# A change to a kernel

A Trainium2 kernel in Tile. Each change is traced through the code before it is run; then its result is given, and at the end why.

## The inputs

From the reference program:

~~~python
D_MODEL = 1024
BATCH = 1
SEQ = 256
DEPTH = 1
DEC_BATCH = 1
DEC_SEQ = 2048
PAST_LEN = 128
CONV_WIDTH = D_MODEL // 2
CONV_GROUPS = 8
CONV_TAPS = 3
N_HEADS = 8
QK_NOPE_DIM = 64
QK_ROPE_DIM = 32
V_HEAD_DIM = 64
ATTN_WIDTH = N_HEADS * V_HEAD_DIM
Q_LORA_RANK = 384
KV_LORA_RANK = 256
MIX_WIDTH = CONV_WIDTH + ATTN_WIDTH
ROPE_THETA = 10000.0
Q_BLOCK = 128
NORM_EPS = 1e-6
SPLIT_SIZES = (CONV_WIDTH, CONV_WIDTH, CONV_WIDTH, CONV_WIDTH,
               Q_LORA_RANK, KV_LORA_RANK, QK_ROPE_DIM, ATTN_WIDTH)
IN_WIDTH = 4 * CONV_WIDTH + Q_LORA_RANK + KV_LORA_RANK + QK_ROPE_DIM + ATTN_WIDTH
kernel_name = "hymba_shortconv_mla_sandwich_encoder"
_drawn_inputs = setup_inputs
def setup_inputs(seed: int = 0) -> dict:
    key = jax.random.key(seed)
    ks = jax.random.split(key, 12)
    f32 = jnp.float32
    nrm = lambda k, shp, scale: (jax.random.normal(k, shp, f32) * scale)
    return {
        "x_prompt": nrm(ks[0], (BATCH, SEQ, D_MODEL), 1.0),
        "x_sample": nrm(ks[1], (DEC_BATCH, DEC_SEQ, D_MODEL), 1.0),
        "norm_pre": 1.0 + nrm(ks[2], (DEPTH, D_MODEL), 0.02),
        "w_in": nrm(ks[3], (DEPTH, D_MODEL, IN_WIDTH), D_MODEL ** -0.5),
        "conv_w": nrm(ks[4], (DEPTH, CONV_TAPS, CONV_WIDTH), CONV_TAPS ** -0.5),
        "q_norm": 1.0 + nrm(ks[5], (DEPTH, Q_LORA_RANK), 0.02),
        "w_uq": nrm(ks[6], (DEPTH, Q_LORA_RANK, N_HEADS * (QK_NOPE_DIM + QK_ROPE_DIM)), Q_LORA_RANK ** -0.5),
        "kv_norm": 1.0 + nrm(ks[7], (DEPTH, KV_LORA_RANK), 0.02),
        "w_ukv": nrm(ks[8], (DEPTH, KV_LORA_RANK, N_HEADS * (QK_NOPE_DIM + V_HEAD_DIM)), KV_LORA_RANK ** -0.5),
        "w_out": nrm(ks[9], (DEPTH, MIX_WIDTH, D_MODEL), MIX_WIDTH ** -0.5),
        "norm_post": 1.0 + nrm(ks[10], (DEPTH, D_MODEL), 0.02),
    }
def setup_inputs(seed=0):
    import zlib
    import numpy as np
    out = dict(_drawn_inputs(seed))
    spreads = {}
    factors = {'q_norm': 8.0, 'kv_norm': 8.0, 'norm_post': 4.123}
    for name, (base, spread) in spreads.items():
        noise = np.random.default_rng([zlib.crc32(name.encode()), seed]).standard_normal(out[name].shape)
        drawn = base * np.exp(spread * noise) if base else spread * noise
        out[name] = __import__('jax').numpy.asarray(drawn.astype(out[name].dtype))
    for name, factor in factors.items():
        out[name] = (out[name] * factor).astype(out[name].dtype)
    return out
~~~

## The kernel

This version passes the check below.

~~~python
from contextlib import ExitStack
import numpy as np
import concourse.bass as bass
import concourse.tile as tile
from concourse import mybir
from concourse.masks import make_identity
from concourse._compat import with_exitstack
F32 = mybir.dt.float32
F32R = mybir.dt.float32r
BF16 = mybir.dt.bfloat16
AF = mybir.ActivationFunctionType
ALU = mybir.AluOpType
AX = mybir.AxisListType
PSUM = bass.MemoryType.PSUM
DRAM = bass.MemoryType.DRAM
P = 128
D = 1024
TS = 2048
TP = 256
T = TS + TP
H = 8
NOPE = 64
ROPE = 32
DQK = NOPE + ROPE
DV = 64
QL = 384
KL = 256
LW = QL + KL + ROPE
CW = 512
EPS = 1e-6
CH = 384
NCH = T // CH
HALF = 3 * CH
SWAP = [(i + 16) % 32 for i in range(32)]
SCALE = float(1.0 / np.sqrt(DQK))
class Ctx:
    pass
def f(ap):
    return ap.bitcast(F32)
def split(nc, hi, lo, src):
    nc.scalar.activation(hi, src, AF.Copy)
    nc.vector.tensor_tensor(lo, src, f(hi), op=ALU.subtract)
def mm3(nc, out, terms):
    n = len(terms)
    for i, (sh, sl, mh, ml) in enumerate(terms):
        nc.tensor.matmul(out, sh, mh, start=(i == 0), stop=False)
        nc.tensor.matmul(out, sh, ml, start=False, stop=False)
        nc.tensor.matmul(out, sl, mh, start=False, stop=(i == n - 1))
def rstd(g, pool, ssq, n, name):
    nc = g.nc
    r = pool.tile([P, 1], F32, tag="rstd", bufs=8, name=name)
    nc.gpsimd.tensor_scalar(r, ssq, 1.0 / n, EPS, op0=ALU.mult, op1=ALU.add)
    nc.gpsimd.tensor_tensor(r, r, g.mhalf, op=ALU.pow)
    return r
def phase1(g, x, w_e, w_lat, npre, qn, kvn, convw):
    nc, tc = g.nc, g.tc
    with ExitStack() as ctx:
        pw = ctx.enter_context(tc.tile_pool(name="p1w", bufs=1))
        pb = ctx.enter_context(tc.tile_pool(name="p1b", bufs=2))
        ps = ctx.enter_context(tc.tile_pool(name="p1ps", bufs=2, space=PSUM))
        g_pre = pw.tile([P, D], F32, name="g_pre")
        g_q = pw.tile([P, QL], F32, name="g_q")
        g_kv = pw.tile([P, KL], F32, name="g_kv")
        cw = pw.tile([P, 4, 3], F32, name="cw")
        wl_hi = pw.tile([P, 8, LW], F32R, name="wl_hi")
        wl_lo = pw.tile([P, 8, LW], F32R, name="wl_lo")
        cu = pw.tile([P, HALF + 4], F32, name="cu")
        gt = pw.tile([P, HALF + 1], F32, name="gt")
        carry = pw.tile([P, 4, 3], F32, name="carry")
        hdn = {}
        xns = {}
        stage = {}
        def load_x(i):
            xt = pb.tile([P, D], F32, tag="xt", bufs=2, name=f"xt{i}")
            nc.sync.dma_start(xt, x[i * P : (i + 1) * P, :])
            ssq = pb.tile([P, 1], F32, tag="ssq", bufs=8, name=f"ssq{i}")
            junk = pb.tile([P, D], BF16, tag="junk", bufs=1, name=f"junk{i}")
            nc.scalar.activation(junk, xt, AF.Square, accum_out=ssq)
            r = rstd(g, pb, ssq, D, f"rx{i}")
            nc.vector.scalar_tensor_tensor(xt, xt, r, g_pre, op0=ALU.mult, op1=ALU.mult)
            xns[i] = xt
        def turn_x(i):
            c, t = divmod(i, 3)
            if t == 0:
                hdn[c] = (
                    pb.tile([P, 8, CH], F32R, tag="hdn_hi", bufs=3, name=f"hdn_hi{c}"),
                    pb.tile([P, 8, CH], F32R, tag="hdn_lo", bufs=3, name=f"hdn_lo{c}"),
                )
            hi, lo = hdn[c]
            xt = xns.pop(i)
            for b in range(2):
                tp = ps.tile([P, 4, P], F32, tag="tp", name=f"tp{i}_{b}")
                for k in range(4):
                    kt = 4 * b + k
                    nc.tensor.transpose(tp[:, k, :], xt[:, kt * P : (kt + 1) * P], g.ident)
                dst = (slice(None), slice(4 * b, 4 * b + 4), slice(t * P, (t + 1) * P))
                split(nc, hi[dst], lo[dst], tp)
        def latents(i):
            c, t = divmod(i, 3)
            hi, lo = hdn[c]
            sl = slice(t * P, (t + 1) * P)
            pq = ps.tile([P, QL], F32, tag="mm", bufs=4, name=f"pq{i}")
            pk = ps.tile([P, KL + ROPE], F32, tag="mm", bufs=4, name=f"pk{i}")
            for o, w in ((pq, slice(0, QL)), (pk, slice(QL, LW))):
                mm3(nc, o, [(hi[:, k, sl], lo[:, k, sl], wl_hi[:, k, w], wl_lo[:, k, w]) for k in range(8)])
            sq = pb.tile([P, 2], F32, tag="ssq2", bufs=4, name=f"sq{i}")
            junk = pb.tile([P, D], BF16, tag="junk", bufs=1, name=f"junkl{i}")
            nc.scalar.activation(junk[:, :QL], pq, AF.Square, accum_out=sq[:, 0:1])
            nc.scalar.activation(junk[:, :KL], pk[:, :KL], AF.Square, accum_out=sq[:, 1:2])
            rq = rstd(g, pb, sq[:, 0:1], QL, f"rq{i}")
            rk = rstd(g, pb, sq[:, 1:2], KL, f"rk{i}")
            ln = pb.tile([P, LW], F32, tag="ln", bufs=2, name=f"ln{i}")
            nc.vector.scalar_tensor_tensor(ln[:, :QL], pq, rq, g_q, op0=ALU.mult, op1=ALU.mult)
            nc.vector.scalar_tensor_tensor(ln[:, QL : QL + KL], pk[:, :KL], rk, g_kv, op0=ALU.mult, op1=ALU.mult)
            nc.scalar.activation(ln[:, QL + KL :], pk[:, KL:], AF.Copy)
            return ln
        def turn_latents(i, ln):
            c, t = divmod(i, 3)
            if t == 0:
                stage[c] = (
                    pb.tile([P, 5, CH], F32, tag="lt", bufs=1, name=f"lt{c}"),
                    pb.tile([ROPE, CH], F32, tag="kpt", bufs=1, name=f"kpt{c}"),
                )
            lt, kp = stage[c]
            sl = slice(t * P, (t + 1) * P)
            ta = ps.tile([P, 3, P], F32, tag="tl", name=f"ta{i}")
            tb = ps.tile([P, 3, P], F32, tag="tl", name=f"tb{i}")
            for k in range(5):
                o = ta[:, k, :] if k < 3 else tb[:, k - 3, :]
                nc.tensor.transpose(o, ln[:, k * P : (k + 1) * P], g.ident)
            nc.tensor.transpose(tb[:ROPE, 2, :], ln[:, QL + KL :], g.ident)
            nc.scalar.activation(lt[:, 0:3, sl], ta, AF.Copy)
            nc.vector.tensor_copy(lt[:, 3:5, sl], tb[:, 0:2, :])
            nc.scalar.activation(kp[:, sl], tb[:ROPE, 2, :], AF.Copy)
            if t == 2:
                tok = slice(c * CH, (c + 1) * CH)
                nc.sync.dma_start(g.lat[:, :, tok], lt)
                nc.sync.dma_start(g.kpe[:, tok], kp)
        wq = []
        def load_w(e, ident):
            w = pb.tile([P, 8, P], F32, tag="w32", bufs=2, name=f"w{ident}")
            nc.sync.dma_start(w, w_e[e])
            hi = pb.tile([P, 8, P], F32R, tag="w_hi", bufs=2, name=f"whi{ident}")
            lo = pb.tile([P, 8, P], F32R, tag="w_lo", bufs=2, name=f"wlo{ident}")
            nc.scalar.activation(hi, w, AF.Copy)
            nc.gpsimd.tensor_tensor(lo, w, f(hi), op=ALU.subtract)
            wq.append((hi, lo))
        seq = [(hf, j, e) for hf in range(2) for j in range(5) for e in range(4)]
        def etile(n):
            hf, j, e = seq[n]
            whi, wlo = wq.pop(0)
            base = 0 if hf == 0 else 1
            for ci in range(3):
                c = 3 * hf + ci
                hi, lo = hdn[c]
                o = ps.tile([P, CH], F32, tag="mm", bufs=4, name=f"o{n}_{ci}")
                mm3(nc, o, [(whi[:, k, :], wlo[:, k, :], hi[:, k, :], lo[:, k, :]) for k in range(8)])
                col = 1 + base + ci * CH
                gcol = base + ci * CH
                if j == 4:
                    za = pb.tile([P, CH], F32, tag="t1", bufs=2, name=f"za{n}_{ci}")
                    nc.scalar.activation(za, o, AF.Silu)
                    nc.sync.dma_start(g.gate[e * P : (e + 1) * P, c * CH : (c + 1) * CH], za)
                    continue
                parts = [(0, CH, col)]
                if c == 5:
                    cut = TS - 5 * CH
                    parts = [(0, cut, col), (cut, CH, col + 1)]
                for a, b, at in parts:
                    cs = cu[:, at + a : at + b]
                    if e == 0:
                        nc.scalar.activation(cs, o[:, a:b], AF.Copy)
                    elif e == 1:
                        nc.vector.tensor_tensor(cs, o[:, a:b], cs, op=ALU.mult)
                gs = gt[:, gcol : gcol + CH]
                if e == 2:
                    nc.scalar.activation(gs, o, AF.Copy)
                elif e == 3:
                    z = pb.tile([P, CH], F32, tag="t1", bufs=2, name=f"z{n}_{ci}")
                    nc.scalar.activation(z, o, AF.Silu)
                    nc.gpsimd.tensor_tensor(gs, gs, z, op=ALU.mult)
                    conv(hf, j, ci)
        def edge(hf, j, before):
            if before:
                if hf == 0:
                    nc.gpsimd.memset(cu[:, 0:1], 0.0)
                else:
                    nc.gpsimd.tensor_copy(cu[:, 0:2], carry[:, j, 0:2])
                    nc.gpsimd.tensor_copy(gt[:, 0:1], carry[:, j, 2:3])
                    nc.gpsimd.memset(cu[:, 2 + TS - HALF : 3 + TS - HALF], 0.0)
                    nc.gpsimd.memset(cu[:, HALF + 3 : HALF + 4], 0.0)
            elif hf == 0:
                nc.gpsimd.tensor_copy(carry[:, j, 0:2], cu[:, HALF - 1 : HALF + 1])
                nc.gpsimd.tensor_copy(carry[:, j, 2:3], gt[:, HALF - 1 : HALF])
        def conv(hf, j, ci):
            c = 3 * hf + ci
            lo_t = c * CH - 1 if c else 0
            hi_t = (c + 1) * CH - 1 if c < 5 else T
            spans = [(lo_t, hi_t)]
            if c == 5:
                spans = [(lo_t, TS), (TS, T)]
            y = pb.tile([P, CH + 1], F32, tag="cy", bufs=2, name=f"cy{hf}_{j}_{ci}")
            for a, b in spans:
                base = a - hf * HALF + (1 if hf == 0 else 2) + (1 if a >= TS else 0)
                n = b - a
                ys = y[:, a - lo_t : b - lo_t]
                nc.scalar.activation(ys, cu[:, base - 1 : base - 1 + n], AF.Copy, scale=cw[:, j, 0:1])
                nc.vector.scalar_tensor_tensor(ys, cu[:, base : base + n], cw[:, j, 1:2], ys, op0=ALU.mult, op1=ALU.add)
                nc.vector.scalar_tensor_tensor(ys, cu[:, base + 1 : base + 1 + n], cw[:, j, 2:3], ys, op0=ALU.mult, op1=ALU.add)
                gb = a - hf * HALF + (0 if hf == 0 else 1)
                nc.gpsimd.tensor_tensor(ys, ys, gt[:, gb : gb + n], op=ALU.mult)
            nc.sync.dma_start(g.mix[j * P : (j + 1) * P, lo_t:hi_t], y[:, : hi_t - lo_t])
        load_x_done = 0
        nc.sync.dma_start(g_pre, npre)
        load_x(0)
        for k in range(8):
            wt = pb.tile([P, LW], F32, tag="wl32", bufs=2, name=f"wl{k}")
            nc.sync.dma_start(wt, w_lat[:, k, :])
            nc.vector.tensor_copy(wl_hi[:, k, :], wt)
            nc.gpsimd.tensor_tensor(wl_lo[:, k, :], wt, f(wl_hi[:, k, :]), op=ALU.subtract)
        nc.sync.dma_start(g_q, qn)
        nc.sync.dma_start(g_kv, kvn)
        nc.sync.dma_start(cw, convw)
        n = 0
        for hf in range(2):
            tiles = list(range(9 * hf, 9 * hf + 9))
            if hf == 0:
                turn_x(0)
            pend = None
            for i in tiles:
                if i + 1 < 9 * hf + 9:
                    load_x(i + 1)
                    turn_x(i + 1)
                ln = latents(i)
                if pend is not None:
                    turn_latents(*pend)
                pend = (i, ln)
            load_w(seq[20 * hf][1] * 4 + seq[20 * hf][2], f"{n}")
            for j in range(5):
                if j < 4:
                    edge(hf, j, True)
                for e in range(4):
                    if n + 1 < 20 * (hf + 1):
                        _, j2, e2 = seq[n + 1]
                        load_w(4 * j2 + e2, f"{n + 1}")
                    if pend is not None:
                        etile(n)
                        turn_latents(*pend)
                        pend = None
                    else:
                        etile(n)
                    n += 1
                if j < 4:
                    edge(hf, j, False)
            if hf == 0:
                load_x(9)
                turn_x(9)
def phase2(g, w_uq, w_uk, w_uv, cosT, sinT):
    nc, tc = g.nc, g.tc
    with ExitStack() as ctx:
        pw = ctx.enter_context(tc.tile_pool(name="p2w", bufs=1))
        pb = ctx.enter_context(tc.tile_pool(name="p2b", bufs=2))
        ps = ctx.enter_context(tc.tile_pool(name="p2ps", bufs=6, space=PSUM))
        ws = {}
        for name, src, kt, n in (("uq", w_uq, 3, 768), ("uk", w_uk, 2, 512), ("uv", w_uv, 2, 512)):
            hi = pw.tile([P, kt, n], F32R, name=f"{name}_hi")
            lo = pw.tile([P, kt, n], F32R, name=f"{name}_lo")
            for k in range(kt):
                wt = pb.tile([P, 768], F32, tag="w32", bufs=2, name=f"{name}{k}")
                nc.sync.dma_start(wt[:, :n], src[:, k, :])
                split(nc, hi[:, k, :], lo[:, k, :], wt[:, :n])
            ws[name] = (hi, lo)
        cs = pw.tile([P, TS], F32, name="cs")
        sn = pw.tile([P, TS], F32, name="sn")
        nc.sync.dma_start(cs, cosT)
        nc.sync.dma_start(sn, sinT)
        chunks = [(i * 512, 512) for i in range(4)] + [(TS, TP)]
        def rope(dst, src, sh_src, pos, n, rows, name):
            t = pb.tile([P, 512], F32, tag="rs", bufs=2, name=f"rs_{name}")
            nc.vector.stream_shuffle(t[:rows, :n], sh_src, SWAP)
            nc.gpsimd.tensor_tensor(t[:rows, :n], t[:rows, :n], sn[:rows, pos : pos + n], op=ALU.mult)
            nc.vector.tensor_tensor(dst, src, cs[:rows, pos : pos + n], op=ALU.mult)
            nc.gpsimd.tensor_tensor(dst, dst, t[:rows, :n], op=ALU.add)
        kp = pw.tile([ROPE, T], F32, name="kp")
        kr = pw.tile([ROPE, T], F32, name="kr")
        kh = pw.tile([ROPE, T], F32R, name="kh")
        kl = pw.tile([ROPE, T], F32R, name="kl")
        nc.sync.dma_start(kp, g.kpe)
        for at, n in chunks:
            sl = slice(at, at + n)
            rope(kr[:, sl], kp[:, sl], kp[:, sl], at % TS, n, ROPE, f"k{at}")
        split(nc, kh, kl, kr)
        nc.sync.dma_start(g.kp[0], f(kh))
        nc.sync.dma_start(g.kp[1], f(kl))
        for ci, (at, n) in enumerate(chunks):
            tok = slice(at, at + n)
            lt = pb.tile([P, 5, 512], F32, tag="lt", name=f"lt{ci}")
            lh = pb.tile([P, 5, 512], F32R, tag="lh", name=f"lh{ci}")
            ll = pb.tile([P, 5, 512], F32R, tag="ll", name=f"ll{ci}")
            nc.sync.dma_start(lt[:, :, :n], g.lat[:, :, tok])
            nc.scalar.activation(lh[:, :, :n], lt[:, :, :n], AF.Copy)
            nc.gpsimd.tensor_tensor(ll[:, :, :n], lt[:, :, :n], f(lh[:, :, :n]), op=ALU.subtract)
            def put(o, dst, rows, heads, d0, name):
                sh = pb.tile([P, 512], F32R, tag="sh", bufs=3, name=f"sh_{name}")
                sl = pb.tile([P, 512], F32R, tag="sl", bufs=3, name=f"sl_{name}")
                split(nc, sh[:, :n], sl[:, :n], o)
                for w, s in ((0, sh), (1, sl)):
                    nc.sync.dma_start(dst[w, heads, d0 : d0 + rows, tok], f(s[:, :n]))
            for m in range(6):
                o = ps.tile([P, 512], F32, tag="o", name=f"q{ci}_{m}")
                hi, lo = ws["uq"]
                msl = slice(m * P, (m + 1) * P)
                mm3(nc, o[:, :n], [(hi[:, k, msl], lo[:, k, msl], lh[:, k, :n], ll[:, k, :n]) for k in range(3)])
                if m < 4:
                    put(o[:, :n], g.q, NOPE, slice(2 * m, 2 * m + 2), 0, f"q{ci}_{m}")
                else:
                    r = pb.tile([P, 512], F32, tag="rp", bufs=2, name=f"rp{ci}_{m}")
                    rope(r[:, :n], o[:, :n], o[:, :n], at % TS, n, P, f"q{ci}_{m}")
                    put(r[:, :n], g.q, ROPE, slice(4 * (m - 4), 4 * (m - 4) + 4), NOPE, f"q{ci}_{m}")
            for m in range(4):
                o = ps.tile([P, 512], F32, tag="o", name=f"k{ci}_{m}")
                hi, lo = ws["uk"]
                msl = slice(m * P, (m + 1) * P)
                mm3(nc, o[:, :n], [(hi[:, k, msl], lo[:, k, msl], lh[:, 3 + k, :n], ll[:, 3 + k, :n]) for k in range(2)])
                put(o[:, :n], g.k, NOPE, slice(2 * m, 2 * m + 2), 0, f"k{ci}_{m}")
            for m in range(n // P):
                o = ps.tile([P, 512], F32, tag="o", name=f"v{ci}_{m}")
                hi, lo = ws["uv"]
                msl = slice(m * P, (m + 1) * P)
                mm3(nc, o, [(lh[:, 3 + k, msl], ll[:, 3 + k, msl], hi[:, k, :], lo[:, k, :]) for k in range(2)])
                sv = pb.tile([P, H, 2 * DV], F32R, tag="sv", bufs=2, name=f"sv{ci}_{m}")
                ov = o.rearrange("p (h d) -> p h d", h=H)
                split(nc, sv[:, :, :DV], sv[:, :, DV:], ov)
                nc.sync.dma_start(g.v[at + m * P : at + (m + 1) * P], f(sv))
def phase3(g):
    nc, tc = g.nc, g.tc
    with ExitStack() as ctx:
        ph = ctx.enter_context(tc.tile_pool(name="p3h", bufs=2))
        pb = ctx.enter_context(tc.tile_pool(name="p3b", bufs=2))
        pss = ctx.enter_context(tc.tile_pool(name="p3s", bufs=4, space=PSUM))
        pst = ctx.enter_context(tc.tile_pool(name="p3t", bufs=3, space=PSUM))
        pso = ctx.enter_context(tc.tile_pool(name="p3o", bufs=1, space=PSUM))
        NT = T // P
        def load_head(h):
            t = Ctx()
            t.h = h
            t.q = [ph.tile([DQK, T], F32R, tag=f"q{w}", name=f"q{w}_{h}") for w in range(2)]
            t.k = [ph.tile([DQK, T], F32R, tag=f"k{w}", name=f"k{w}_{h}") for w in range(2)]
            t.v = ph.tile([P, NT, 2 * DV], F32R, tag="v", name=f"v_{h}")
            t.gate = ph.tile([DV, T], F32, tag="gate", bufs=1, name=f"gate_{h}")
            for w in range(2):
                nc.sync.dma_start(f(t.k[w][:NOPE]), g.k[w, h])
                nc.sync.dma_start(f(t.k[w][NOPE:]), g.kp[w])
                nc.sync.dma_start(f(t.q[w]), g.q[w, h])
            nc.sync.dma_start(f(t.v), g.v[:, h, :].rearrange("(n p) d -> p n d", p=P))
            nc.sync.dma_start(t.gate, g.gate[h * DV : (h + 1) * DV, :])
            return t
        units = []
        for h in range(H):
            for u in range(TS // P):
                units.append((h, u * P, 0, TS))
            for u in range(TP // P):
                units.append((h, TS + u * P, TS, TP))
        heads = {}
        probs = {}
        turned = {}
        cur = {}
        def score_quarter(n, b):
            h, q0, k0, nk = units[n]
            t = heads[h]
            qs = slice(q0, q0 + P)
            if b == 0:
                mx = pb.tile([P, 4], F32, tag="mx", bufs=4, name=f"mx{n}")
                cur[n] = (mx, [])
            mx, tiles = cur[n]
            w = min(512, nk)
            tiles.append(pss.tile([P, 512], F32, tag="s", name=f"s{n}_{b}"))
            s = tiles[-1][:, :w]
            ks = slice(k0 + b * w, k0 + (b + 1) * w)
            mm3(nc, s, [(t.q[0][:, qs], t.q[1][:, qs], t.k[0][:, ks], t.k[1][:, ks])])
            nc.vector.reduce_max(mx[:, b : b + 1], s, axis=AX.X)
            if b == quarters(n) - 1:
                sm = pb.tile([P, 12], F32, tag="sm", bufs=4, name=f"sm{n}")
                nc.vector.tensor_scalar(sm[:, 0 : b + 1], mx[:, 0 : b + 1], -SCALE, None, op0=ALU.mult, op1=ALU.min, accum_out=sm[:, 4:5])
                probs[n] = pb.tile([P, TS], F32, tag="p", bufs=3, name=f"p{n}")
                cur[n] = (sm, tiles)
        def exponent(n, b):
            h, q0, k0, nk = units[n]
            sm, tiles = cur[n]
            nq = quarters(n)
            w = min(512, nk)
            p = probs[n]
            nc.scalar.activation(p[:, b * w : (b + 1) * w], tiles[b][:, :w], AF.Exp, bias=sm[:, 4:5], scale=SCALE, accum_out=sm[:, 5 + b : 6 + b])
            if b < nq - 1:
                return
            del cur[n]
            def normal():
                if nq > 1:
                    nc.vector.tensor_reduce(sm[:, 9:10], sm[:, 5 : 5 + nq], axis=AX.X, op=ALU.add)
                nc.vector.reciprocal(sm[:, 10:11], sm[:, 9:10] if nq > 1 else sm[:, 5:6])
                for a in range(0, nk, 1024):
                    ws = slice(a, min(a + 1024, nk))
                    nc.gpsimd.tensor_scalar(p[:, ws], p[:, ws], sm[:, 10:11], 1.0, op0=ALU.mult, op1=ALU.mult)
            later.append((2, normal))
        def turn_quarter(n, b):
            h, q0, k0, nk = units[n]
            u = n % 2
            kts = min(4, nk // P)
            if u == 0:
                turned[n, b] = [
                    pb.tile([P, 4, 2 * P], F32R, tag=f"pt{w}", bufs=7, name=f"pt{w}_{n}_{b}") for w in range(2)
                ]
            hi, lo = turned[n - u, b]
            tp = pst.tile([P, 4, P], F32, tag="t", name=f"t{n}_{b}")
            p = probs[n]
            for k in range(kts):
                nc.tensor.transpose(tp[:, k, :], p[:, (4 * b + k) * P : (4 * b + k + 1) * P], g.ident)
            dst = (slice(None), slice(0, kts), slice(u * P, (u + 1) * P))
            nc.scalar.activation(hi[dst], tp[:, :kts, :], AF.Copy)
            return lambda: nc.vector.tensor_tensor(lo[dst], tp[:, :kts, :], f(hi[dst]), op=ALU.subtract)
        acc = {}
        later = []
        def values(n, b):
            h, q0, k0, nk = units[n]
            t = heads[h]
            nq = max(1, nk // 512)
            kts = min(4, nk // P)
            if b == 0:
                acc[n] = pso.tile([P, 2 * P], F32, tag="o", name=f"o{n}")
            o = acc[n]
            for k in range(kts):
                vt = t.v[:, k0 // P + 4 * b + k, :]
                for w in range(2):
                    nc.tensor.matmul(o, vt, turned[n, b][w][:, k, :], start=(b == 0 and k == 0 and w == 0), stop=(b == nq - 1 and k == kts - 1 and w == 1))
            del turned[n, b]
            if b == nq - 1:
                return finish(n)
        def finish(n):
            h, q0, k0, nk = units[n]
            t = heads[h]
            o = acc.pop(n)
            top = pb.tile([DV, 2 * P], F32, tag="top", bufs=2, name=f"top{n}")
            nc.scalar.activation(top, o[DV:, :], AF.Copy)
            def rest():
                res = pb.tile([DV, 2 * P], F32, tag="res", bufs=2, name=f"res{n}")
                nc.vector.tensor_tensor(res, o[:DV, :], top, op=ALU.add)
                nc.gpsimd.tensor_tensor(res, res, t.gate[:, q0 : q0 + 2 * P], op=ALU.mult)
                nc.sync.dma_start(g.mix[CW + h * DV : CW + (h + 1) * DV, q0 : q0 + 2 * P], res)
            later.append((1, rest))
        def quarters(n):
            return max(1, units[n][3] // 512)
        heads[0] = load_head(0)
        NU = len(units)
        ctx.enter_context(tc.manual_schedule(engines={mybir.EngineType.PE, mybir.EngineType.DVE, mybir.EngineType.Activation}))
        for n in range(NU + 6):
            if n < NU and n % 18 == 4 and units[n][0] + 1 < H:
                heads[units[n][0] + 1] = load_head(units[n][0] + 1)
            t = n - 2
            v0 = t - 1 if t % 2 else t - 2
            todo, later[:] = list(later), []
            nq = quarters(n) if n < NU else 0
            ns = quarters(t) if 0 <= t < NU else 0
            def due(at):
                for a, fn in todo:
                    if a == at:
                        fn()
            vq = []
            if 0 <= v0 < NU:
                m = quarters(v0)
                vq = list(range(m // 2) if t % 2 else range(m // 2, m))
            lows = []
            if nq:
                score_quarter(n, 0)
            due(1)
            if ns:
                lows.append(turn_quarter(t, 0))
            if nq > 1:
                score_quarter(n, 1)
            due(2)
            for b in range(2, nq):
                score_quarter(n, b)
            for b in range(1, 4):
                if b < ns:
                    lows.append(turn_quarter(t, b))
                while lows:
                    lows.pop(0)()
                if b >= 2 and vq:
                    values(v0, vq.pop(0))
                if b - 1 < nq:
                    exponent(n, b - 1)
            for b in range(3, nq):
                exponent(n, b)
def phase4(g, x, w_out, npost, y):
    nc, tc = g.nc, g.tc
    with ExitStack() as ctx:
        pw = ctx.enter_context(tc.tile_pool(name="p4w", bufs=1))
        pb = ctx.enter_context(tc.tile_pool(name="p4b", bufs=2))
        ps = ctx.enter_context(tc.tile_pool(name="p4ps", bufs=4, space=PSUM))
        hi = pw.tile([P, 8, D], F32R, name="wo_hi")
        lo = pw.tile([P, 8, D], F32R, name="wo_lo")
        for k in range(8):
            wt = pb.tile([P, D], F32, tag="w32", bufs=3, name=f"wo{k}")
            nc.sync.dma_start(wt, w_out[:, k, :])
            split(nc, hi[:, k, :], lo[:, k, :], wt)
        g_post = pw.tile([P, D], F32, name="g_post")
        nc.sync.dma_start(g_post, npost)
        mix = g.mix.rearrange("(k p) t -> p k t", p=P)
        for i in range(T // P):
            sl = slice(i * P, (i + 1) * P)
            m = pb.tile([P, 8, P], F32, tag="m", bufs=3, name=f"m{i}")
            mh = pb.tile([P, 8, P], F32R, tag="mh", name=f"mh{i}")
            ml = pb.tile([P, 8, P], F32R, tag="ml", name=f"ml{i}")
            xt = pb.tile([P, D], F32, tag="xt", bufs=3, name=f"xr{i}")
            nc.sync.dma_start(m, mix[:, :, sl])
            nc.sync.dma_start(xt, x[sl, :])
            nc.scalar.activation(mh, m, AF.Copy)
            nc.gpsimd.tensor_tensor(ml, m, f(mh), op=ALU.subtract)
            o = ps.tile([P, D], F32, tag="o", name=f"o{i}")
            for b in range(2):
                w = slice(b * 512, (b + 1) * 512)
                mm3(nc, o[:, w], [(mh[:, k, :], ml[:, k, :], hi[:, k, w], lo[:, k, w]) for k in range(8)])
            ssq = pb.tile([P, 1], F32, tag="ssq", bufs=4, name=f"ssqo{i}")
            junk = pb.tile([P, D], BF16, tag="junk", bufs=1, name=f"junko{i}")
            nc.scalar.activation(junk, o, AF.Square, accum_out=ssq)
            r = rstd(g, pb, ssq, D, f"ro{i}")
            yt = pb.tile([P, D], F32, tag="yt", name=f"yt{i}")
            nc.vector.scalar_tensor_tensor(yt, o, r, g_post, op0=ALU.mult, op1=ALU.mult)
            nc.vector.tensor_tensor(yt, yt, xt, op=ALU.add)
            nc.sync.dma_start(y[sl, :], yt)
@with_exitstack
def tile_encoder(ctx, tc, x, w_e, w_lat, w_uq, w_uk, w_uv, w_out, convw, npre, qn, kvn, npost, cosT, sinT, y, debug=None):
    nc = tc.nc
    g = Ctx()
    g.nc, g.tc = nc, tc
    dram = ctx.enter_context(tc.tile_pool(name="scratch", bufs=1, space=DRAM))
    cpool = ctx.enter_context(tc.tile_pool(name="const", bufs=1))
    g.lat = dram.tile([P, 5, T], F32, name="lat_s")
    g.kpe = dram.tile([ROPE, T], F32, name="kpe_s")
    g.gate = dram.tile([CW, T], F32, name="gate_s")
    g.mix = dram.tile([D, T], F32, name="mix_s")
    g.q = dram.tile([2, H, DQK, T], F32, name="q_s")
    g.k = dram.tile([2, H, NOPE, T], F32, name="k_s")
    g.kp = dram.tile([2, ROPE, T], F32, name="kp_s")
    g.v = dram.tile([T, H, 2 * DV], F32, name="v_s")
    g.ident = cpool.tile([P, P], F32, name="ident")
    make_identity(nc, g.ident)
    g.mhalf = cpool.tile([P, 1], F32, name="mhalf")
    nc.gpsimd.memset(g.mhalf, -0.5)
    stop = debug[0] if debug else 4
    phase1(g, x, w_e, w_lat, npre, qn, kvn, convw)
    if stop >= 2:
        phase2(g, w_uq, w_uk, w_uv, cosT, sinT)
    if stop >= 3:
        phase3(g)
    if stop >= 4:
        phase4(g, x, w_out, npost, y)
    if debug:
        for name, ap in debug[1].items():
            n = min(ap.shape[0], getattr(g, name).shape[0])
            nc.sync.dma_start(ap[:n], getattr(g, name)[:n])
def _layout(i):
    c = np.ascontiguousarray
    w = {}
    w["x"] = np.concatenate([i["x_sample"][0], i["x_prompt"][0]], axis=0)
    w_in = i["w_in"][0].reshape(8, P, -1).transpose(1, 0, 2)
    starts = [s * CW + j * P for j in range(4) for s in (0, 2, 1, 3)]
    starts += [2720 + j * P for j in range(4)]
    w["w_e"] = c(np.stack([w_in[:, :, s : s + P] for s in starts]))
    w["w_lat"] = c(w_in[:, :, 2048:2720])
    uq = i["w_uq"][0].reshape(3, P, H, DQK)
    uq = np.concatenate([uq[..., :NOPE].reshape(3, P, -1), uq[..., NOPE:].reshape(3, P, -1)], axis=2)
    w["w_uq"] = c(uq.transpose(1, 0, 2))
    ukv = i["w_ukv"][0].reshape(2, P, H, NOPE + DV)
    w["w_uk"] = c(ukv[..., :NOPE].reshape(2, P, -1).transpose(1, 0, 2))
    w["w_uv"] = c(ukv[..., NOPE:].reshape(2, P, -1).transpose(1, 0, 2))
    w["w_out"] = c(i["w_out"][0].reshape(8, P, D).transpose(1, 0, 2))
    w["convw"] = c(i["conv_w"][0].reshape(3, 4, P).transpose(2, 1, 0))
    for n, s in (("npre", "norm_pre"), ("qn", "q_norm"), ("kvn", "kv_norm"), ("npost", "norm_post")):
        w[n] = c(np.broadcast_to(i[s][0], (P, i[s].shape[1])))
    f32 = np.float32
    freqs = f32(1.0) / (f32(10000.0) ** (np.arange(0, ROPE, 2, dtype=f32) / f32(ROPE)))
    ang = np.arange(TS, dtype=f32)[None, :] * freqs[:, None]
    cos, sin = np.cos(ang), np.sin(ang)
    w["cosT"] = c(np.tile(cos, (8, 1)))
    w["sinT"] = c(np.tile(np.concatenate([-sin, sin], axis=0), (4, 1)))
    return w
def kernel(**inputs):
    import concourse.bacc as _bacc
    from concourse.bass_utils import run_bass_kernel_spmd as _run
    nc = _bacc.Bacc("TRN2", target_bir_lowering=False, num_devices=1)
    arrays, args = {}, []
    for name, a in _layout({k: np.asarray(v) for k, v in inputs.items()}).items():
        arrays[f"in_{name}_dram"] = a
        args.append(nc.dram_tensor(f"in_{name}_dram", a.shape, mybir.dt.from_np(a.dtype), kind="ExternalInput").ap())
    args.append(nc.dram_tensor("out_0_dram", (T, D), F32, kind="ExternalOutput").ap())
    with tile.TileContext(nc) as tc:
        tile_encoder(tc, *args)
    r = _run(nc, [arrays], core_ids=[0])
    y = r.results[0]["out_0_dram"]
    return y[TS:][None].copy(), y[:TS][None].copy()
~~~

## The check

Each version is built for the chip and then run in the instruction-level simulator with its race detector on. The run must end, and the outputs must be finite and agree with the reference within bounds. A version can fail by a data race, a semaphore race, a deadlock, NaN or inf, wrong values, a read of memory that it has not written, or a refusal by the build. The simulator fills memory that was never written with NaN and refuses most reads of bytes that still belong to an earlier tile. Tile gives a tile its slot at its first write; tiles of one tag take their slots in the order in which the code first writes them, while other ready work may be reordered; a deadlock over slots is found when the kernel is built.

## Change 1, to the kernel above

~~~diff
--- before.py
+++ after.py
@@ -340,156 +340,187 @@
         pss = ctx.enter_context(tc.tile_pool(name="p3s", bufs=4, space=PSUM))
         pst = ctx.enter_context(tc.tile_pool(name="p3t", bufs=3, space=PSUM))
         pso = ctx.enter_context(tc.tile_pool(name="p3o", bufs=1, space=PSUM))
-        NT = T // P
+        NT = TS // P
+        NQ = TP // P
         def load_head(h):
             t = Ctx()
-            t.h = h
-            t.q = [ph.tile([DQK, T], F32R, tag=f"q{w}", name=f"q{w}_{h}") for w in range(2)]
-            t.k = [ph.tile([DQK, T], F32R, tag=f"k{w}", name=f"k{w}_{h}") for w in range(2)]
+            t.q = [ph.tile([DQK, TS], F32R, tag=f"q{w}", name=f"q{w}_{h}") for w in range(2)]
+            t.k = [ph.tile([DQK, TS], F32R, tag=f"k{w}", name=f"k{w}_{h}") for w in range(2)]
             t.v = ph.tile([P, NT, 2 * DV], F32R, tag="v", name=f"v_{h}")
-            t.gate = ph.tile([DV, T], F32, tag="gate", bufs=1, name=f"gate_{h}")
+            t.gate = ph.tile([DV, TS], F32, tag="gate", bufs=1, name=f"gate_{h}")
+            if h < H:
+                for w in range(2):
+                    nc.sync.dma_start(f(t.k[w][:NOPE]), g.k[w, h, :, :TS])
+                    nc.sync.dma_start(f(t.k[w][NOPE:]), g.kp[w, :, :TS])
+                    nc.sync.dma_start(f(t.q[w]), g.q[w, h, :, :TS])
+                nc.sync.dma_start(f(t.v), g.v[:TS, h, :].rearrange("(n p) d -> p n d", p=P))
+                nc.sync.dma_start(t.gate, g.gate[h * DV : (h + 1) * DV, :TS])
+                return t
             for w in range(2):
-                nc.sync.dma_start(f(t.k[w][:NOPE]), g.k[w, h])
-                nc.sync.dma_start(f(t.k[w][NOPE:]), g.kp[w])
-                nc.sync.dma_start(f(t.q[w]), g.q[w, h])
-            nc.sync.dma_start(f(t.v), g.v[:, h, :].rearrange("(n p) d -> p n d", p=P))
-            nc.sync.dma_start(t.gate, g.gate[h * DV : (h + 1) * DV, :])
+                ks = f(t.k[w]).rearrange("d (h t) -> d h t", h=H)
+                nc.sync.dma_start(ks[:NOPE], g.k[w, :, :, TS:].rearrange("h d t -> d h t"))
+                for i in range(H):
+                    nc.sync.dma_start(ks[NOPE:, i], g.kp[w, :, TS:])
+                nc.sync.dma_start(f(t.q[w]).rearrange("d (h t) -> d h t", h=H), g.q[w, :, :, TS:].rearrange("h d t -> d h t"))
+            for i in range(NQ):
+                src = g.v[TS + i * P : TS + (i + 1) * P]
+                nc.sync.dma_start(f(t.v).rearrange("p (h n) d -> p h n d", h=H)[:, :, i], src)
+            nc.sync.dma_start(t.gate.rearrange("d (h t) -> d h t", h=H), g.gate[:, TS:].rearrange("(h d) t -> d h t", h=H))
             return t
-        units = []
-        for h in range(H):
-            for u in range(TS // P):
-                units.append((h, u * P, 0, TS))
-            for u in range(TP // P):
-                units.append((h, TS + u * P, TS, TP))
+        units = [(h, u) for h in range(H) for u in range(TS // P)] + [(H, 0), (H, 1)]
+        NU = len(units)
         heads = {}
         probs = {}
         turned = {}
         cur = {}
         def score_quarter(n, b):
-            h, q0, k0, nk = units[n]
+            h, u = units[n]
             t = heads[h]
-            qs = slice(q0, q0 + P)
             if b == 0:
-                mx = pb.tile([P, 4], F32, tag="mx", bufs=4, name=f"mx{n}")
+                mx = pb.tile([P, 8], F32, tag="mx", bufs=4, name=f"mx{n}")
                 cur[n] = (mx, [])
             mx, tiles = cur[n]
-            w = min(512, nk)
-            tiles.append(pss.tile([P, 512], F32, tag="s", name=f"s{n}_{b}"))
-            s = tiles[-1][:, :w]
-            ks = slice(k0 + b * w, k0 + (b + 1) * w)
-            mm3(nc, s, [(t.q[0][:, qs], t.q[1][:, qs], t.k[0][:, ks], t.k[1][:, ks])])
-            nc.vector.reduce_max(mx[:, b : b + 1], s, axis=AX.X)
-            if b == quarters(n) - 1:
-                sm = pb.tile([P, 12], F32, tag="sm", bufs=4, name=f"sm{n}")
-                nc.vector.tensor_scalar(sm[:, 0 : b + 1], mx[:, 0 : b + 1], -SCALE, None, op0=ALU.mult, op1=ALU.min, accum_out=sm[:, 4:5])
+            s = pss.tile([P, 512], F32, tag="s", name=f"s{n}_{b}")
+            tiles.append(s)
+            if h < H:
+                qs, ks = slice(u * P, (u + 1) * P), slice(b * 512, (b + 1) * 512)
+                mm3(nc, s, [(t.q[0][:, qs], t.q[1][:, qs], t.k[0][:, ks], t.k[1][:, ks])])
+                nc.vector.reduce_max(mx[:, b : b + 1], s, axis=AX.X)
+            else:
+                at = (4 * u + b) * TP
+                for i in range(NQ):
+                    qs, ks = slice(at + i * P, at + (i + 1) * P), slice(at, at + TP)
+                    mm3(nc, s[:, i * TP : (i + 1) * TP], [(t.q[0][:, qs], t.q[1][:, qs], t.k[0][:, ks], t.k[1][:, ks])])
+                nc.vector.reduce_max(mx[:, 2 * b : 2 * b + 2], s.rearrange("p (a k) -> p a k", a=NQ), axis=AX.X)
+            if b == 3:
+                sm = pb.tile([P, 24], F32, tag="sm", bufs=4, name=f"sm{n}")
+                if h < H:
+                    nc.vector.tensor_scalar(sm[:, 20:24], mx[:, 0:4], -SCALE, None, op0=ALU.mult, op1=ALU.min, accum_out=sm[:, 0:1])
+                else:
+                    nc.vector.tensor_scalar(sm[:, 0:8], mx, -SCALE, None, op0=ALU.mult)
                 probs[n] = pb.tile([P, TS], F32, tag="p", bufs=3, name=f"p{n}")
                 cur[n] = (sm, tiles)
         def exponent(n, b):
-            h, q0, k0, nk = units[n]
+            h, u = units[n]
             sm, tiles = cur[n]
-            nq = quarters(n)
-            w = min(512, nk)
             p = probs[n]
-            nc.scalar.activation(p[:, b * w : (b + 1) * w], tiles[b][:, :w], AF.Exp, bias=sm[:, 4:5], scale=SCALE, accum_out=sm[:, 5 + b : 6 + b])
-            if b < nq - 1:
+            if h < H:
+                nc.scalar.activation(p[:, b * 512 : (b + 1) * 512], tiles[b], AF.Exp, bias=sm[:, 0:1], scale=SCALE, accum_out=sm[:, 8 + b : 9 + b])
+            else:
+                for i in range(NQ):
+                    c = NQ * b + i
+                    nc.scalar.activation(p[:, c * TP : (c + 1) * TP], tiles[b][:, i * TP : (i + 1) * TP], AF.Exp, bias=sm[:, c : c + 1], scale=SCALE, accum_out=sm[:, 8 + c : 9 + c])
+            if b < 3:
                 return
             del cur[n]
             def normal():
-                if nq > 1:
-                    nc.vector.tensor_reduce(sm[:, 9:10], sm[:, 5 : 5 + nq], axis=AX.X, op=ALU.add)
-                nc.vector.reciprocal(sm[:, 10:11], sm[:, 9:10] if nq > 1 else sm[:, 5:6])
-                for a in range(0, nk, 1024):
-                    ws = slice(a, min(a + 1024, nk))
-                    nc.gpsimd.tensor_scalar(p[:, ws], p[:, ws], sm[:, 10:11], 1.0, op0=ALU.mult, op1=ALU.mult)
+                if h < H:
+                    nc.vector.tensor_reduce(sm[:, 12:13], sm[:, 8:12], axis=AX.X, op=ALU.add)
+                    nc.vector.reciprocal(sm[:, 16:17], sm[:, 12:13])
+                    for a in range(0, TS, 1024):
+                        ws = slice(a, a + 1024)
+                        nc.gpsimd.tensor_scalar(p[:, ws], p[:, ws], sm[:, 16:17], 1.0, op0=ALU.mult, op1=ALU.mult)
+                else:
+                    nc.vector.reciprocal(sm[:, 16:24], sm[:, 8:16])
+                    for c in range(8):
+                        ws = slice(c * TP, (c + 1) * TP)
+                        nc.gpsimd.tensor_scalar(p[:, ws], p[:, ws], sm[:, 16 + c : 17 + c], 1.0, op0=ALU.mult, op1=ALU.mult)
             later.append((2, normal))
         def turn_quarter(n, b):
-            h, q0, k0, nk = units[n]
-            u = n % 2
-            kts = min(4, nk // P)
-            if u == 0:
+            h, u = units[n]
+            if h == H or u % 2 == 0:
                 turned[n, b] = [
                     pb.tile([P, 4, 2 * P], F32R, tag=f"pt{w}", bufs=7, name=f"pt{w}_{n}_{b}") for w in range(2)
                 ]
-            hi, lo = turned[n - u, b]
+            hi, lo = turned[n if h == H else n - u % 2, b]
             tp = pst.tile([P, 4, P], F32, tag="t", name=f"t{n}_{b}")
             p = probs[n]
-            for k in range(kts):
+            for k in range(4):
                 nc.tensor.transpose(tp[:, k, :], p[:, (4 * b + k) * P : (4 * b + k + 1) * P], g.ident)
-            dst = (slice(None), slice(0, kts), slice(u * P, (u + 1) * P))
-            nc.scalar.activation(hi[dst], tp[:, :kts, :], AF.Copy)
-            return lambda: nc.vector.tensor_tensor(lo[dst], tp[:, :kts, :], f(hi[dst]), op=ALU.subtract)
+            if h < H:
+                sl = slice(u % 2 * P, (u % 2 + 1) * P)
+                hs, ls, src = hi[:, :, sl], lo[:, :, sl], tp
+            else:
+                hs, ls = (x[:, :NQ, :].rearrange("p k (q t) -> p q k t", q=NQ) for x in (hi, lo))
+                src = tp.rearrange("p (q k) t -> p q k t", q=NQ)
+            nc.scalar.activation(hs, src, AF.Copy)
+            return lambda: nc.vector.tensor_tensor(ls, src, f(hs), op=ALU.subtract)
         acc = {}
         later = []
         def values(n, b):
-            h, q0, k0, nk = units[n]
+            h, u = units[n]
             t = heads[h]
-            nq = max(1, nk // 512)
-            kts = min(4, nk // P)
-            if b == 0:
-                acc[n] = pso.tile([P, 2 * P], F32, tag="o", name=f"o{n}")
-            o = acc[n]
+            if h == H:
+                o = pso.tile([P, 2 * P], F32, tag="o", name=f"o{n}_{b}")
+            else:
+                if b == 0:
+                    acc[n] = pso.tile([P, 2 * P], F32, tag="o", name=f"o{n}")
+                o = acc[n]
+            pt = turned.pop((n, b))
+            first, last = (True, True) if h == H else (b == 0, b == 3)
+            kts = NQ if h == H else 4
             for k in range(kts):
-                vt = t.v[:, k0 // P + 4 * b + k, :]
+                vt = t.v[:, ((4 * u + b) * NQ if h == H else 4 * b) + k, :]
                 for w in range(2):
-                    nc.tensor.matmul(o, vt, turned[n, b][w][:, k, :], start=(b == 0 and k == 0 and w == 0), stop=(b == nq - 1 and k == kts - 1 and w == 1))
-            del turned[n, b]
-            if b == nq - 1:
-                return finish(n)
-        def finish(n):
-            h, q0, k0, nk = units[n]
-            t = heads[h]
-            o = acc.pop(n)
-            top = pb.tile([DV, 2 * P], F32, tag="top", bufs=2, name=f"top{n}")
+                    nc.tensor.matmul(o, vt, pt[w][:, k, :], start=first and k + w == 0, stop=last and k == kts - 1 and w == 1)
+            if not last:
+                return
+            row, q0, gq = (CW + h * DV, u * P, u * P) if h < H else (CW + (4 * u + b) * DV, TS, (4 * u + b) * TP)
+            top = pb.tile([DV, 2 * P], F32, tag="top", bufs=2, name=f"top{n}_{b}")
             nc.scalar.activation(top, o[DV:, :], AF.Copy)
             def rest():
-                res = pb.tile([DV, 2 * P], F32, tag="res", bufs=2, name=f"res{n}")
+                res = pb.tile([DV, 2 * P], F32, tag="res", bufs=2, name=f"res{n}_{b}")
                 nc.vector.tensor_tensor(res, o[:DV, :], top, op=ALU.add)
-                nc.gpsimd.tensor_tensor(res, res, t.gate[:, q0 : q0 + 2 * P], op=ALU.mult)
-                nc.sync.dma_start(g.mix[CW + h * DV : CW + (h + 1) * DV, q0 : q0 + 2 * P], res)
-            later.append((1, rest))
-        def quarters(n):
-            return max(1, units[n][3] // 512)
+                nc.gpsimd.tensor_tensor(res, res, t.gate[:, gq : gq + 2 * P], op=ALU.mult)
+                nc.sync.dma_start(g.mix[row : row + DV, q0 : q0 + 2 * P], res)
+            if n >= NU - 4:
+                rest()
+            else:
+                later.append((1, rest))
         heads[0] = load_head(0)
-        NU = len(units)
         ctx.enter_context(tc.manual_schedule(engines={mybir.EngineType.PE, mybir.EngineType.DVE, mybir.EngineType.Activation}))
-        for n in range(NU + 6):
-            if n < NU and n % 18 == 4 and units[n][0] + 1 < H:
+        for n in range(NU + 4):
+            if n < NU and n % 16 == 4 and units[n][0] + 1 <= H:
                 heads[units[n][0] + 1] = load_head(units[n][0] + 1)
             t = n - 2
-            v0 = t - 1 if t % 2 else t - 2
+            sc, tr = n < NU, 0 <= t < NU
+            vq = []
+            if tr and units[t][0] == H:
+                vq = [(t, b) for b in range(4)]
+            if units[min(max(t, 0), NU - 1)][0] < H or t == NU - 2:
+                v0 = t - 1 if t % 2 else t - 2
+                if v0 >= 0:
+                    vq = [(v0, b) for b in ((0, 1) if t % 2 else (2, 3))] + vq
             todo, later[:] = list(later), []
-            nq = quarters(n) if n < NU else 0
-            ns = quarters(t) if 0 <= t < NU else 0
             def due(at):
                 for a, fn in todo:
                     if a == at:
                         fn()
-            vq = []
-            if 0 <= v0 < NU:
-                m = quarters(v0)
-                vq = list(range(m // 2) if t % 2 else range(m // 2, m))
             lows = []
-            if nq:
+            if sc:
                 score_quarter(n, 0)
             due(1)
-            if ns:
+            if tr:
                 lows.append(turn_quarter(t, 0))
-            if nq > 1:
+            if sc:
                 score_quarter(n, 1)
             due(2)
-            for b in range(2, nq):
-                score_quarter(n, b)
+            for b in (2, 3):
+                if sc:
+                    score_quarter(n, b)
             for b in range(1, 4):
-                if b < ns:
+                if tr:
                     lows.append(turn_quarter(t, b))
                 while lows:
                     lows.pop(0)()
                 if b >= 2 and vq:
-                    values(v0, vq.pop(0))
-                if b - 1 < nq:
+                    values(*vq.pop(0))
+                if sc:
                     exponent(n, b - 1)
-            for b in range(3, nq):
-                exponent(n, b)
+            if sc:
+                exponent(n, 3)
+            for v in vq:
+                values(*v)
 def phase4(g, x, w_out, npost, y):
     nc, tc = g.nc, g.tc
     with ExitStack() as ctx:
~~~

### Trace

1. Diff, in order.
- `load_head`: tiles of tags q0, q1, k0, k1, v and gate shrink from T=2304 to TS=2048 columns; a ninth "head", h=8, packs the prompt of all eight heads.
- `units`: 128 sample units plus (8,0) and (8,1), so NU=130.
- `score_quarter`: `mx` 4→8 columns, `sm` 12→24; for h=8 two score groups go into one bank of tag s.
- `exponent`/`normal`: new `sm` columns; eight row blocks for h=8.
- `turn_quarter`: for h=8 a permuted 4-D view into pt0/pt1.
- `values`: `finish` is merged in; h=8 uses one accumulator per b; `rest()` runs at once for n>=126.
- Main loop: load at n%16==4, a new `vq`, and a tail of `values`.

2. Who writes head 8's bytes? `ks` is [96,8,256], 8·256=2048. `ks[:NOPE]` takes [64,8,256] from `g.k[w,:,:,TS:]`; `ks[NOPE:, i]` for i=0..7 covers the other 32 rows. q takes [96,8,256]. v as `p (h n) d` has slots 2h+n; i=0,1 each fill [128,8,128] from 128 token rows. gate as `d (h t)` takes [64,8,256]. Every element is written, by the correct source. Each view splits only free dims and keeps the partition as dim 0, as the Trainium skill's SBUF page requires.

3. Scores, h=8, u=1, b=3: at=7·256=1792, head 7. i=0 uses query columns 1792:1920 and writes s[:,0:256]; i=1 uses 1920:2048 and writes s[:,256:512]; keys are 1792:2048. Does the second `start` destroy the first half? The first group has finished by then, and the Trainium skill's PSUM page says that `first_mm` clears bits, not data, and TensorE writes land in issue order. The first half keeps its data. `reduce_max` over [128,2,256] gives mx[:,6:8]. All eight columns are written before `tensor_scalar(sm[:,0:8], mx, ...)`.

4. `sm` columns. Sample: negated maxima 20:24, min in 0, sums 8..11, total 12, reciprocal 16. Unwritten mx[:,4:8] is not read. Prompt: 0:8 biases, 8:16 sums (c=2b+i), 16:24 reciprocals. No block overlaps another, and each read follows its write. p column c·256 is head 4u+b, query tile i.

5. Turning, h=8: transpose k' takes p columns (4b+k')·128, where k'=2i+k (query tile i, key tile k). `src` as `p (q k) t -> p q k t` gives q=i and key k. `hs` is hi[:, :2, :] viewed p q k t, so element (q,k,t) lands at hi[:,k,128q+t]. Keys are on partitions and 256 queries run along the row. Only k=0,1 are written and `kts = NQ` reads only those. Three free dims per operand: the skill describes an operand as a start address with up to four step/count pairs besides the partition, and names three 3-D patterns for tensor_tensor, so the count fits. One PSUM input and one SBUF input go to VectorE, which is allowed.

6. Values: vt is t.v[:, (4u+b)·2+k], the head's own token tile. Output columns are TS:TS+256, row CW+(4u+b)·64, gate column (4u+b)·256. Sample pairs write u·128 .. +256 for even u, 2048 tokens per head. mix rows 512..1023 are complete for phase 4.

7. `vq` by hand.
- n=0,1 (t=-2,-1): v0=-4, then -2, so none. t=0: v0=-2, none.
- t=1: (0,0),(0,1). t=2: (0,2),(0,3).
- Middle, t=112: v0=110, b 2,3.
- t=126: (124,2),(124,3). t=127: (126,0),(126,1).
- t=128=NU-2: (126,2),(126,3), then (128,0..3). `values(126,3)` sits at b=3, after which the tail loop runs the four.
- t=129: unit is 8 and t is not NU-2, so only (129,0..3): the first two at b=2,3 after turns 2 and 3, the rest in the tail.
- t=130,131: index clamped to 129, empty.
Each (n,b) is popped once, after its tile has been written.

8. Can tag pt run out of its 7 slots? At t even, two old tiles (b=2,3) plus four new make 6. At t=128: 126's two plus 128's four, 6 again; all are consumed in that iteration before t=129 takes four. No wait on a later instruction.

9. Does the single `o` slot form a cycle? `values(126,3)` calls `rest()` at once, so the DVE add that releases it is issued before `values(128,0)` asks for the slot. In (128,0)→(128,1) the PE waits for the ACT `top` copy and the DVE add, both already earlier in their fixed orders; neither needs later PE work. The 124 pair is deferred: appended at n=128, run by `due(1)` at n=129 before `values(126,0)`. That order holds too. `top` and `res` have two slots and are drained by the add, the GpSimd multiply and the store.

10. Gate, one slot: head 8's load is written at n=116 while head 7 reads its gate until `rest(126)` at n=130. Could that DMA block the mix stores which `res` needs? SP is not among the manually scheduled engines, so the gate DMA can be placed when its slot frees, while ready stores go ahead. Its first reader is `rest(128,0)`, after `rest(126)` in order. k, q, v for head 8 reuse head 6's slots, last read at n=114 (`values(110,3)`), and are first read at n=128.

11. Other slots: s has 4, freed by the four exponents of unit n before unit n+1. t has 3, with each `lows` popped right after. p has 3: n, n-1, n-2 live, and n-3 was turned in iteration n-1. `normal(129)` runs at n=130 before turn at n=131. `later` ends empty, since the last three finishes run at once. PSUM stays 4+3+1=8 banks; SBUF tiles shrink or keep their size apart from tiny `mx` and `sm`.

12. Forecast: no fault follows from the lines. The riskiest new access is the permuted write `hs` with its matching read `pt[w][:, k, :]`; `kts = NQ if h == H else 4` keeps the read to the written half. Small risk remains in operand-shape checks on the three-free-dim views. A pass is expected.

Verdict before the run: it passes the check (chance of passing: 86 in 100).

### Result

The version passed the check.

## Why change 1 passed

A near version deadlocked:

~~~text
DeadlockException: Deadlock detected!
Tile gate_8_16387 (needed by I-16410, InstDMACopy from kernel.py::368) is waiting for a slot of tag 'gate' of pool 'p3h' (bufs=1); all of that tag's slots are held by gate_7_15037.
Tile o128_0_17680 (needed by I-17681, InstMatmult from kernel.py::465) is waiting for a slot of tag 'o' of pool 'p3o' (bufs=1); all of that tag's slots are held by o126_17587.
If the tiles on a line above must be live at the same time, raise bufs= for their tag or give some of them another tag.
  line 627, in kernel: with tile.TileContext(nc) as tc:
~~~

From that version to this one:

~~~diff
--- before.py
+++ after.py
@@ -474,5 +474,5 @@
                 nc.gpsimd.tensor_tensor(res, res, t.gate[:, gq : gq + 2 * P], op=ALU.mult)
                 nc.sync.dma_start(g.mix[row : row + DV, q0 : q0 + 2 * P], res)
-            if h == H:
+            if n >= NU - 4:
                 rest()
             else:
~~~

The riskiest place is the hand-over from head 7 to the prompt in the iteration n=130 (t=128). It issues `values(126,3)` and then, in its tail, `values(128,0)`. Tag o has one slot (`bufs=1`), so the matmul for o128_0 needs the DVE add inside `rest(126)`, which reads o126, to have run.

Here `if n >= NU - 4:` (NU - 4 = 126) calls `rest()` at once, so that add precedes the request in the code.

The near version had `if h == H:`. Pair 126 belongs to head 7, so its `rest` went to `later`, which is run only by `due(1)` at n=131. Prompt results still ran at once, so `rest(128,0)` stood ahead of `rest(126)` on DVE, whose order `tc.manual_schedule` fixes. The add for 128 waits for its matmul, the matmul for the o slot, and the slot for the add behind it.

The message names that wait: o128_0 needs a slot held by o126. Its other line follows: gate_8 waits for gate_7, whose last reader is the multiply in `rest(126)`. The deciding rule, from the code and the message, is that, where engine order is fixed, a single slot's last reader must not be issued behind an instruction of its own engine that waits for the next tile of that slot. The pass is a simulator result; a chip run was not run.

The trace in hindsight. The forecast was right. Step 9 decided it: "`values(126,3)` calls `rest()` at once", before `values(128,0)` asks for the slot. Step 10 tied the gate to the same `rest(126)`.

Step 8 has a false count: "four new make 6", and "6 again" at t=128. The loop issues `values(v0, 2)` before `turn_quarter(t, 3)`, so at most five pt tiles of a tag are live in issue order, both in the middle and at t=128; seven slots suffice either way. Step 11 has two slips that change nothing. Its "each `lows` popped right after" is not true of quarter 0, whose subtraction is popped only after `turn_quarter(t, 1)`, so two of the three t slots are live at once. Its "last three finishes" are nine: one for 126 and four each for 128 and 129.

The result settles, for the build and simulator, the three-free-dim views, on which step 12 left a small risk, and the placing of the gate load.

To carry over. When work deferred to a later iteration meets work done at once, check at the switch that the deferred last reader of each single-slot tile is issued before the next tile of that tag is first written, on engines whose order is fixed by hand.
